# A change to a kernel

A Trainium2 kernel in Tile. Each change is traced through the code before it is run; then its result is given, and at the end why.

## The inputs

From the reference program:

~~~python
D_MODEL = 1024
BATCH = 1
SEQ = 512
DEPTH = 2
N_MIXERS = 4
RMS_EPS = 1e-6
LN_EPS = 1e-5
NEG_INF = -1e30
BIG = 1e9
D_FF = -(-8 * D_MODEL // (3 * 256)) * 256
CONV_WIDTH = 31
NSA_HEAD_DIM = 64
NSA_HEADS = D_MODEL // NSA_HEAD_DIM
NSA_KV_GROUPS = 4
NSA_CMP_BLOCK = 32
NSA_CMP_STRIDE = 16
NSA_SLC_BLOCK = 64
NSA_TOP_N = 16
NSA_LOCAL_BLOCKS = 2
NSA_WINDOW = 512
NSA_Q_CHUNK = 32
NSA_PROJ = NSA_HEADS * NSA_HEAD_DIM + 6 * NSA_KV_GROUPS * NSA_HEAD_DIM + 3 * NSA_HEADS
ROPE_THETA = 500000.0
ROPE_DIMS = NSA_HEAD_DIM // 4
S5_GROUP = 16
S5_STATE = 64
S5_N_GROUPS = D_MODEL // S5_GROUP
POOL_WINDOWS = (2, 4, 8, 16)
POOL_GROUP = D_MODEL // len(POOL_WINDOWS)
kernel_name = 'hybrid_conv_nsa_s5_pool_trunk'
~~~

The reference program's inputs, by name, type and shape:

~~~text
x: float32 [1, 512, 1024]
positions: int32 [512]
norm_mix: float32 [2, 1024]
norm_ffn: float32 [2, 1024]
ffn_w_in: float32 [2, 1024, 5632]
ffn_w_out: float32 [2, 2816, 1024]
conv_w_in: float32 [1, 1024, 2048]
conv_b_in: float32 [1, 2048]
conv_w_dw: float32 [1, 31, 1024]
conv_b_dw: float32 [1, 1024]
conv_ln_g: float32 [1, 1024]
conv_ln_b: float32 [1, 1024]
conv_w_out: float32 [1, 1024, 1024]
nsa_w_in: float32 [1, 1024, 2608]
nsa_q_gain: float32 [1, 64]
nsa_k_gain: float32 [1, 3, 64]
nsa_cmp_pos: float32 [1, 2, 32, 64]
nsa_cmp_w1: float32 [1, 2, 2048, 64]
nsa_cmp_b1: float32 [1, 2, 64]
nsa_cmp_w2: float32 [1, 2, 64, 64]
nsa_w_out: float32 [1, 1024, 1024]
s5_lam_re: float32 [0, 64, 64]
s5_lam_im: float32 [0, 64, 64]
s5_log_step: float32 [0, 64]
s5_b_re: float32 [0, 64, 64, 16]
s5_b_im: float32 [0, 64, 64, 16]
s5_c_re: float32 [0, 64, 16, 64]
s5_c_im: float32 [0, 64, 16, 64]
s5_d: float32 [0, 1024]
s5_w_glu: float32 [0, 1024, 2048]
s5_b_glu: float32 [0, 2048]
pool_w: float32 [0, 4, 256, 256]
pool_scale: float32 [0, 1024]
~~~

## The kernel

This version passes the check below. Parts that the changes do not touch are left out, as marked.

~~~python
import math
from contextlib import ExitStack
import numpy as np
import concourse.bass as bass
import concourse.tile as tile
from concourse import mybir
from concourse._compat import with_exitstack
F32 = mybir.dt.float32
F32R = mybir.dt.float32r
BF16 = mybir.dt.bfloat16
I32 = mybir.dt.int32
AF = mybir.ActivationFunctionType
ALU = mybir.AluOpType
AX = mybir.AxisListType
PSUM = bass.MemoryType.PSUM
P = 128
T = 512
D = 1024
NK = 8
# ... lines 20 to 22 left out
TAPS = 31
# ... lines 24 to 29 left out
V_BA, V_BG, V_BDW, V_LNG, V_LNB = 32, 40, 48, 56, 64
# ... lines 31 to 34 left out
C_CADD = 128
C_CMUL = C_CADD + 256
NCST = C_CMUL + 128
N_MASK = 0
N_VM = 128
N_SEL = N_VM + 256
N_ST = N_SEL + 64
N_E = N_ST + 12
NNSA = N_E + 768
DVE_CONV = (0, 2, 3)
POOL_CONV = (1,)
# ... lines 46 to 58 stand in the diff
WARM0 = 10
WARMS = {"t": 2, "r": 5}
ROOT_AT = (8, 21)
LOW_LAG = 3
QV_ORDER = (0, 1, 2, 3, 4, 5, 6, 7, 8, 9)
VW = (304, 256)
NSA_HOOKS = ("", "", "a", "b", "", "", "", "lc")
Q_MID = {0: ("oa", "kz"), 1: ("ob",), 2: ("k0", "k1", "cm", "kr"), 4: ("s2", "qz", "m", "v3"), 5: ("qr",),
         6: ("s3", "v4"), 7: ("s4", "v5")}
Q_END = {0: ("ka",), 1: ("kc",), 2: ("k2", "k3", "v2"), 3: ("k4", "k5"), 4: ("qa",), 5: ("o",),
         7: ("p", "p0")}
VHOOKS = (((("s5", "p1"), "z1", (), ("zr", "z2")), (("p4", "p5", "p6"), (), (), ()),
           ((), (), (), ("p2", "p3", "p7"))),
          (((), (), "S0", "S1"), ("S2", "S3", ("S4", "p8"), "S5"), ((), "S6", "S7", ())))
EVAC_V = ((1, 3), (1, 3))
ATT = {
    "PE": "S03 f2:2 f11:2 f10:2 a S00 S02 S13 C:2 b S01 c S10 f01:1 f00:1 O2:2 O1:2 O3:2 O0:2 d S12 S11",
    "DVE": "a b R12:1 R11:1 R03 Ef11:2 R00 r12:1 R02 Ef10:2 c r10:1 R01 R13 r02 R10 L:3 d r00",
    "ACT": "X13:1 Ef2:2 X12:1 a b X10:1 c H:3 X11:1 X03 X00 X02 X01 d Ef01:1 Ef00:1",
# ... lines 78 to 82 left out
FFN_H = ((1, 1), (2, 2))
NREG = 4
NST = NF - NREG
# ... lines 86 to 98 left out
OUT_SUMS = ((2, 3, (2,)), (3, 3, (2, 0)), (5, 3, (2, 0, 1)), (6, 0, (2,)))
# ... lines 100 to 105 left out
def _two_pi_pieces():
    rest, out = 2.0 * math.pi, []
    for _ in range(4):
# ... lines 109 to 116 left out
def trunk(ctx: ExitStack, tc: tile.TileContext, A, out):
    nc = tc.nc
    cst = ctx.enter_context(tc.tile_pool(name="cst", bufs=1))
    xp = ctx.enter_context(tc.tile_pool(name="xp", bufs=1))
    wp = ctx.enter_context(tc.tile_pool(name="wp", bufs=3))
    tp = ctx.enter_context(tc.tile_pool(name="tp", bufs=2))
    hx = [ExitStack()]
    hps = [hx[0].enter_context(tc.tile_pool(name="hp", bufs=1, reuse_waits="tile"))]
    cnt = [0]
    def nm(s):
        cnt[0] += 1
        return f"{s}_{cnt[0]}"
# ... lines 129 to 171 left out
    raws, raw_dma, split, los = {}, {}, {}, set()
    pin = {}
    def after(a, b):
        if b is not None:
            tc.add_manual_dep(a.ins, b.ins.name, mybir.DependencyInfo(
                mybir.DependencyClass.NoSync, mybir.DependencyReason.DATA), reason="order")
        return a
    state = {"next": 0, "end": 18}
    hold = [False]
# ... lines 181 to 184 left out
    def w_dma(i, eng=None):
        if i in raws or i >= len(units):
            return
        ap, cols = units[i]
        t = wp.tile([P, 1024], F32, tag="wr", name=f"wr{i}")
        raw_dma[i] = parted(after((eng or nc.sync).dma_start(t[:, :cols], ap), state.get("behind")))
        raws[i] = t
    def w_hi(i):
        if i in split or i >= len(units):
            return
        w_dma(i)
        cols = units[i][1]
        hi = wp.tile([P, 1024], F32R, tag="wh", name=f"wh{i}", bufs=2)
        lo = wp.tile([P, 1024], F32R, tag="wl", name=f"wl{i}", bufs=2)
        state["wh"] = parted(after(nc.scalar.activation(hi[:, :cols], raws[i][:, :cols], AF.Copy), pin.get(AF)))
        split[i] = (hi, lo)
    def w_lo(i=None):
        i = state["next"] if i is None else i
        if i in los or i not in split:
            return
        cols = units[i][1]
        hi, lo = split[i]
        parted(after(nc.vector.tensor_tensor(lo[:, :cols], raws[i][:, :cols], hi[:, :cols], ALU.subtract), pin.get(ALU)))
        los.add(i)
# ... lines 209 to 231 left out
    cb = cx0.enter_context(tc.tile_pool(name="cb", bufs=1, side="right"))
    ph = cb.tile([P, NPH], F32, name="ph")
# ... lines 234 to 239 left out
    def v(col, n=1):
        return vec[:, col:col + n]
    ones1 = cst.tile([P, 1], F32, name="ones1")
    nc.gpsimd.memset(ones1, 1.0 / D)
    onesb = cst.tile([P, P], F32, name="onesb")
# ... lines 245 to 248 left out
        held(nc.tensor.matmul(ps, wh, xh, start=first, stop=False))
        held(nc.tensor.matmul(ps, wh, xl, start=False, stop=False))
        held(nc.tensor.matmul(ps, wl, xh, start=False, stop=last))
# ... lines 252 to 256 left out
        for _ in range(3):
# ... lines 258 to 267 left out
    def warm(ps, n, behind=None):
        for _ in range(n):
            after(nc.tensor.matmul(ps.rearrange("p (a b) -> p a b", a=4), zb,
                                   zb[:, None, :].to_broadcast([P, 4, P]), start=True, stop=True), behind)
    hh, hl = [None] * NK, [None] * NK
    def split_hi(m, gcol):
        hh[m] = hps[0].tile([P, T], F32R, tag=f"hh{m}", name=nm(f"hh{m}"))
        parted(nc.scalar.activation(hh[m], x[m], AF.Copy, scale=v(gcol + m)))
    def split_lo(m, gcol):
        hl[m] = hps[0].tile([P, T], F32R, tag=f"hl{m}", name=nm(f"hl{m}"))
# ... lines 278 to 292 left out
        ps = pool.tile([P, T], F32, tag=tag, name=nm("ssq"))
# ... lines 294 to 300 left out
    def norm_b(r, pool, tag):
        ps2 = pool.tile([P, T], F32, tag=tag, name=nm("rbc"))
        for t in range(4):
            held(nc.tensor.matmul(ps2[:, t * P:(t + 1) * P], r[:, t:t + 1].to_broadcast([P, P]), ident,
                                  start=True, stop=True))
        R = tp.tile([P, T], F32, tag="Rb", name=nm("Rb"), bufs=1)
        nc.scalar.activation(R, ps2, AF.Copy)
        return R
    def proj_start(pool, tag, xh, xl, hooks=None, pre=None, low_last=False):
        hooks = hooks or {}
        pss = [pool.tile([P, T], F32, tag=tag, name=nm("pp")) for _ in range(4)]
        if pre:
            pre(0)
        for i in range(4):
            wh, wl = next_w()
            for k2 in range(2):
                k = 2 * i + k2
                if pre and k + 1 < NK:
                    pre(k + 1)
                for m in range(4):
                    c = slice(k2 * T + m * P, k2 * T + (m + 1) * P)
                    if low_last:
                        first, last = k == 0, k == NK - 1
                        kept = tc.keep_in_program_order
                        kept(nc.tensor.matmul(pss[m], wh[:, c], xh[k], start=first, stop=False))
                        kept(nc.tensor.matmul(pss[m], wl[:, c], xh[k], start=False, stop=False))
                        if m < 3:
                            continue
                        for n in range(4):
                            c = slice(k2 * T + n * P, k2 * T + (n + 1) * P)
                            kept(nc.tensor.matmul(pss[n], wh[:, c], xl[k], start=False, stop=last))
                        continue
                    mm3(pss[m], wh[:, c], wl[:, c], xh[k], xl[k], k == 0, k == NK - 1)
                    if (k, m) in hooks:
                        hooks[k, m]()
                if k2 == 0:
                    w_lo()
# ... lines 338 to 362 stand in the diff
                kept = tc.keep_in_program_order
                kept(nc.tensor.matmul(ps, wh[:, c], xh[k], start=k == 0, stop=False))
                kept(nc.tensor.matmul(ps, wh[:, c], xl[k], start=False, stop=False))
                kept(nc.tensor.matmul(ps, wl[:, c], xh[k], start=False, stop=k == NK - 1))
            else:
                mm3(ps, wh[:, c], wl[:, c], xh[k], xl[k], k == 0, k == NK - 1)
            if k == 3:
                w_lo()
                if mid:
                    mid()
        return ps
    angles = [tc.dram_tile([P, T], F32, name=nm("angle")) for _ in range(2)]
    def rope_tables(new, follow):
        pos = new(I32)
        pf, n, sinT, cosT = (new(F32) for _ in range(4))
# ... lines 378 to 381 left out
        yield lambda: follow(nc.gpsimd.dma_start(pos, A["positions"].partition_broadcast(P)))
        yield g("tensor_copy", pf, pos)
        yield g("tensor_scalar", pf, pf, v(V_INVF), None, ALU.mult)
        yield g("tensor_scalar", n, pf, 1.0 / (2.0 * math.pi), big, ALU.mult, ALU.add)
        yield g("tensor_scalar", n, n, -big, None, ALU.add)
        for c in _two_pi_pieces():
            yield g("scalar_tensor_tensor", pf, n, -c, pf, ALU.mult, ALU.add)
        yield g("tensor_scalar", pf, pf, lim, -lim, ALU.min, ALU.max)
        yield lambda: (follow(nc.scalar.activation(sinT, pf, AF.Sin)), follow(nc.scalar.activation(n, pf, AF.Abs)),
                       follow(nc.scalar.activation(cosT, n, AF.Sin, bias=halfpi, scale=-1.0)))
        yield g("tensor_scalar", sinT, sinT, v(V_SGN), None, ALU.mult)
        yield lambda: (nc.gpsimd.dma_start(angles[0], cosT), nc.gpsimd.dma_start(angles[1], sinT))
    def conv_module():
        with ExitStack() as cx:
            cp = cx.enter_context(tc.tile_pool(name="cp", bufs=1, side="right"))
            ct = cx.enter_context(tc.tile_pool(name="ct", bufs=2, side="right"))
            pa = cx.enter_context(tc.tile_pool(name="pa", bufs=1, space=PSUM))
            px = ExitStack()
            pm = px.enter_context(tc.tile_pool(name="pm", bufs=4, space=PSUM))
            pc = px.enter_context(tc.tile_pool(name="pc", bufs=2, space=PSUM))
            warm(pc.tile([P, T], F32, tag="pc", name="warm"), WARM0)
            u = [cp.tile([P, 32 + T], F32, tag=f"u{i}", name=f"u{i}") for i in range(NK)]
            for i in range(NK):
                nc.gpsimd.memset(u[i][:, :32], 0.0)
            vch = [t[:, 32:] for t in u]
            vt = [None] * NK
            band = {}
            def load_band(j):
                t = cp.tile([P, 320, 16], F32, tag="bd", bufs=BAND_BUFS, name=f"bd{j}")
                for h in range(2):
                    tc.keep_in_program_order(nc.gpsimd.dma_start(t[:, 160 * h:160 * h + 160], A["bands"][j, :, 160 * h:160 * h + 160]))
                band[j] = t
            pend = [pm.tile([P, T], F32, tag="pm", name=nm("pp")) for _ in range(2)]
            pe = tc.keep_in_program_order
            hold[0] = True
            def square(k):
                pe(nc.scalar.activation(vch[k], x[k], AF.Square))
            def gather(a, b):
                pe(nc.vector.tensor_tensor(vch[a], vch[a], vch[b], ALU.add))
            for i in range(NK // 2):
                a, b = 2 * i, 2 * i + 1
                split_hi(a, V_NM0)
                if i == 3:
                    split_hi(b, V_NM0)
                    w_hi(i)
                else:
                    w_hi(i)
                    split_hi(b, V_NM0)
                split_lo(a, V_NM0)
                if i == 3:
                    split_lo(b, V_NM0)
                    w_lo(i)
                else:
                    w_lo(i)
                    split_lo(b, V_NM0)
                state["next"] += 1
                for k in range(i, i + 4):
                    w_dma(k)
                if i == 2:
                    load_tables()
                wh, wl = split[i]
                for w, z, k in (((wh, hh, a), (wh, hl, a), (wl, hh, a), (wh, hh, b), (wl, hh, b), (wh, hl, b)) if i < 3
                                else ((wh, hh, a), (wh, hh, b), (wh, hl, a), (wh, hl, b), (wl, hh, a), (wl, hh, b))):
                    for m in range(2):
                        c = slice(k % 2 * 256 + m * P, k % 2 * 256 + (m + 1) * P)
                        pe(nc.tensor.matmul(pend[m], w[:, c], z[k], start=k == 0 and w is wh and z is hh,
                                            stop=k == NK - 1 and z is (hh if w is wl else None) and i == 3))
            for k in range(6):
                square(k)
            w_hi(4)
            square(6)
            square(7)
            w_hi(5)
# ... lines 455 to 458 left out
            gather(0, 4)
            w_lo(4)
            gather(0, 6)
            gather(0, 7)
            w_lo(5)
            hold[0] = False
            acc = vch[0]
            held = ct.tile([P, 1], F32, name="held", bufs=1)
            tc.keep_in_program_order(nc.gpsimd.tensor_copy(held, hl[NK - 1][:, :1]))
            for n in range(BAND_BUFS):
                load_band(n)
# ... lines 470 to 535 stand in the diff
                        taps.pop(0)()
            def views():
                z = tc.dram_tile([8, P, 64], F32, name=nm("swap"))
                return z.rearrange("r p t -> p r t"), z.rearrange("r (c g) t -> (r c) g t", g=8)
            def conv_pe_load(i):
# ... lines 541 to 585 stand in the diff
            def ln_shift(i):
# ... lines 587 to 615 stand in the diff
                ce, q, n = sh["g", PE_CONV[j]]
                for g0 in range(0, 8, n):
# ... lines 618 to 626 stand in the diff
                ps = pm.tile([P, 4, 2, 2, 32], F32, tag="pm", name="lnrt")
                for b in range(4):
                    w = nc.tensor.transpose(ps[:, b].rearrange("p a b c -> p (a b c)"),
                                            rows[:, 2 * b:2 * b + 2].rearrange("p a t -> p (a t)"), ident)
                last["pe"] = w
                st = sh["st"] = ct.tile([P, 2, 4], F32, name="st4", bufs=1)
                nc.vector.tensor_reduce(st, ps[:, :, :, :, 0].rearrange("p t h e -> p e t h"), AX.X, ALU.add)
            def ln_rows():
                red = ct.tile([P, 64], F32, name="red", bufs=1)
                nc.vector.tensor_reduce(red, sh["G"].rearrange("p g t -> p t g"), AX.X, ALU.add)
                ps = pa.tile([P, 8], F32, tag="pst", name="lnpt", bufs=1)
                for o in range(2):
                    w = nc.tensor.matmul(ps[64 * o:64 * o + 64], red, ph[:, 32 + 8 * o:40 + 8 * o], start=True, stop=True)
                st = sh["st"]
                nc.vector.tensor_tensor(st, st, ps.rearrange("p (e b) -> p e b", e=2), ALU.add)
                mean, msq = st[:, 0], st[:, 1]
                def spread(z, tag):
                    pb = pa.tile([P, T], F32, tag=tag, name=nm("lnb"), bufs=1)
                    for b in range(4):
                        w = nc.tensor.matmul(by_phase(pb)[:, 2 * b:2 * b + 2], z[:, b:b + 1].to_broadcast([P, P]),
# ... lines 647 to 649 left out
                warm(sh["w"], WARMS["t"], w)
                var = ct.tile([P, 4], F32, name="var4", bufs=1)
                nc.vector.scalar_tensor_tensor(var, mean, -1.0, mean, ALU.mult, ALU.mult)
                nc.vector.tensor_tensor(var, var, msq, ALU.add)
                nc.vector.tensor_scalar(var, var, 0.0, LN_EPS, ALU.max, ALU.add)
                t = ct.tile([P, 4], F32, name="sd4", bufs=1)
                rs = ct.tile([P, 4], F32, name="rs4", bufs=1)
                nc.scalar.activation(t, var, AF.Sqrt)
                nc.vector.reciprocal(rs, t)
                nc.vector.scalar_tensor_tensor(t, rs, -0.5, rs, ALU.mult, ALU.mult)
                nc.vector.tensor_tensor(t, t, var, ALU.mult)
                sh["end"] = nc.vector.scalar_tensor_tensor(rs, t, 1.5, rs, ALU.add, ALU.mult)
                rb, w = spread(rs, "pa")
# ... lines 663 to 728 stand in the diff
            w_lo(18)
            rs, mr = ln_rows()
            px.close()
            po = cx.enter_context(tc.tile_pool(name="po", bufs=6, space=PSUM, reuse_waits="tile"))
            ah, al = [], []
            chain = {sh["end"].ins.engine: sh["end"]}
            def kept(z):
                chain[z.ins.engine] = after(z, chain.get(z.ins.engine))
                return z
            def ln_low(i):
                h_, l_, y = box[i]
                kept(nc.vector.tensor_tensor(l_, y, h_, ALU.subtract))
            def ln_out(i):
                if i in PE_CONV:
                    vch[i] = cp.tile([P, T], F32, tag="c", bufs=4, name=f"c{i}")
                    kept(nc.vector.tensor_tensor(by_phase(vch[i]), vt[i], by_phase(mr), ALU.subtract))
                else:
                    kept(nc.vector.tensor_tensor(vch[i], vch[i], mr, ALU.subtract))
                pin[ALU] = kept(nc.vector.tensor_tensor(vch[i], vch[i], rs, ALU.mult))
                y = ct.tile([P, T], F32, tag="A", bufs=3, name=f"lny{i}")
                if i == 0:
                    box["a"] = [cp.tile([P, NK, T], F32R, tag="bd", bufs=BAND_BUFS, name=f"a{s}") for s in range(2)]
                h_, l_ = (z[:, i, :] for z in box["a"])
                for z in (h_, y):
                    pin[AF] = kept(nc.scalar.activation(z, vch[i], AF.Silu, scale=v(V_LNG + i), bias=v(V_LNB + i)))
                box[i] = h_, l_, y
                ah.append(h_)
                al.append(l_)
                if i:
                    ln_low(i - 1)
                if i == NK - 1:
                    ln_low(i)
            box = {}
            pss = proj_start(po, "po", ah, al, pre=ln_out, low_last=True)
            state["behind"] = None
            pin.clear()
            acc = new_acc()
            follow = dict(chain) | {last["pool"].ins.engine: last["pool"]}
            def table(dt):
                return cp.tile([P, 8, 68], dt, tag="uf", bufs=len(PE_CONV), name=nm("tab")).rearrange(
                    "p a b -> p (a b)")[:, :T]
            tables = list(rope_tables(table, lambda z: after(z, follow[z.ins.engine])))
            for m in range(NK):
                ps = pss[m] if m < 4 else proj_tile(po, "po", ah, al)
                nc.vector.tensor_tensor(x[m], x[m], ps, ALU.add)
                finish_x(m, V_NF0, acc, nc.vector)
                for _ in range(3 if m > 2 else 0):
                    if tables:
                        tables.pop(0)()
            assert not tables
        return acc
    def ffn(acc, gnext, layer):
        gcol = (V_NF0, V_NF1)[layer]
        H = T // 2
        pe = tc.keep_in_program_order
        with ExitStack() as cx:
            fp = cx.enter_context(tc.tile_pool(name="fp", bufs=1, side="right", reuse_waits="tile"))
            ft = cx.enter_context(tc.tile_pool(name="ft", bufs=1, side="right", reuse_waits="tile"))
            pm = cx.enter_context(tc.tile_pool(name="fpm", bufs=6, space=PSUM, reuse_waits="tile"))
            pa = cx.enter_context(tc.tile_pool(name="fpa", bufs=2, space=PSUM, reuse_waits="tile"))
            so = cx.enter_context(tc.tile_pool(name="so", bufs=1, side="right", reuse_waits="tile"))
# ... lines 790 to 793 left out
            def norm_1():
                with tc.high_priority(offset=200):
                    box["r"] = norm_a(acc, pa, "pa")
                pin[ALU] = state["root"]
            def norm_2():
                box["R"] = norm_b(box["r"], pa, "pa")
            hold[0] = "pe"
            pss = proj_start(pm, "pm", hh, hl, {FFN_H[0]: norm_1, FFN_H[1]: norm_2})
            hold[0] = False
            pin.clear()
            R = box["R"]
# ... lines 805 to 818 left out
                    ys[f] = hps[0].tile([P, T], F32, tag=f"h{'hl'[k // NK]}{k % NK}", name=nm("y"))
# ... lines 820 to 856 left out
            S, S2, raw, part = {}, {}, {}, {}
# ... lines 858 to 864 left out
            def s_base(k, u, eng=None):
                p, q_, _ = OUT_SUMS[k]
                n = "S6" if p == 6 else "S"
                if k == 0 and u < 3:
                    sums[n, u] = so.tile([P, 2 * T], F32, tag="S", bufs=3, name=nm("So"))[:, :UC]
# ... lines 870 to 872 left out
            def s_more(k, u):
                p, _, qs = OUT_SUMS[k]
                pe(nc.gpsimd.dma_start(sums["S6" if p == 6 else "S", u], quarter(layer, qs[-1], u)[0], accum_op=ALU.add))
            def s_pre(n):
                if n < NST:
                    S[n] = so.tile([P, 2 * T], F32, tag="S", bufs=3, name=nm("S"))
# ... lines 879 to 906 left out
            def block(ps, w, k, o, wide, first, last):
                wh, wl = w
# ... lines 909 to 924 left out
            def bank():
                return pm.tile([P, T], F32, tag="pm", name=nm("st"))
# ... lines 927 to 942 left out
            def pair(n, prev):
                q = dict(n=n, a=bank())
                last = n == NST - 1
# ... lines 946 to 992 left out
                    mids.append(proj_tile(pm, "pm", fixed=True))
# ... lines 994 to 1006 left out
            hps[0] = hx[0].enter_context(tc.tile_pool(name="hp", bufs=1, reuse_waits="tile"))
# ... lines 1008 to 1013 left out
            pss, w = {}, next_w(False)
            def plain(w, blocks, k0=0):
                wh, wl = w
                for k, (m, f) in enumerate(blocks, k0):
                    if m not in pss:
                        pss[m] = bank() if m < 3 else pa.tile([P, T], F32, tag="pa", name=nm("st"))
# ... lines 1020 to 1033 left out
            def half(h, i, t):
# ... lines 1035 to 1069 left out
                hi = wp.tile([P, 1024], F32R, tag="wh", name=nm("soh"), bufs=2)
                lo = wp.tile([P, 1024], F32R, tag="wl", name=nm("sol"), bufs=2)
                pe(nc.scalar.activation(hi[:, :n], z, AF.Copy))
                return (hi, lo), lambda: pe(nc.vector.tensor_tensor(lo[:, :n], z, hi[:, :n], ALU.subtract))
            AD, B = {}, {}
# ... lines 1075 to 1101 left out
            todo = {}
            def at(key, *fs):
                todo.setdefault(key, []).extend(fs)
# ... lines 1105 to 1190 left out
    def nsa(acc, gnext):
# ... lines 1192 to 1199 left out
        def pool(cxx, name, bufs, **kw):
            return cxx.enter_context(tc.tile_pool(name=name, bufs=bufs, **kw))
# ... lines 1202 to 1232 left out
        def rs_a(ps, spread=True):
# ... lines 1234 to 1246 left out
            pt = p2.tile([P, 4, n], F32, tag="p2", name=nm("qat"))
# ... lines 1248 to 1265 left out
            py = p2.tile([P, T], F32, tag="p2", name=nm("qyt"))
# ... lines 1267 to 1277 left out
        p2 = pool(p2x, "ap2", 3, space=PSUM, reuse_waits="tile")
# ... lines 1279 to 1289 left out
        kr = [qk.tile([P, 16, 2, 32], F32, tag="S", name=f"kr{c}", bufs=3) for c in range(2)]
# ... lines 1291 to 1299 left out
        box = {}
        def norm_1():
            box["r"] = norm_a(acc, p2, "p2", epsa)
        def norm_2():
            box["R"] = norm_b(box["r"], p2, "p2")
# ... lines 1305 to 1311 left out
        pss = proj_start(px, "px", hh, hl, nsa_hooks())
        rt, R = box["r"], box["R"]
        def to_cmp(c, a):
            return kr[c][:, :, a, :].rearrange("p q n -> p n q")
        def cmp_move(c):
            kb[c] = qk.tile([P, 8, 2, 66], F32, tag="S", name=f"kb{c}", bufs=3)
            for par in range(2):
                nc.gpsimd.dma_start(kb[c][:, :, par, 64:], A["cpos"][:, c])
                for o in range(2):
                    src = kr[c][par * 64:par * 64 + 64].rearrange("p (q o) a n -> p q o (a n)", o=2)[:, :, o, :]
# ... lines 1322 to 1408 left out
            z = p2.tile([P, 65], F32, tag="p2", name=nm("z"))
# ... lines 1410 to 1435 left out
                pks = [p2.tile([P, DH], F32, tag="p2", name=nm("pk")) for _ in range(1 + c)]
# ... lines 1437 to 1465 left out
        fixed = [False]
        def kept(z):
            return tc.keep_in_program_order(z) if fixed[0] else z
        def q_pair(p):
# ... lines 1470 to 1484 left out
            def low(jj):
                z = own["l", jj] = qk.tile([P, T], F32R, tag="q2", name=nm("ql"), bufs=Q2B)
                kept(nc.vector.tensor_tensor(z, oT[2 * p + jj], own["h", jj], ALU.subtract))
                S = qk.tile([P, 1088], F32R, tag="S", name=nm("St"), bufs=3)
# ... lines 1489 to 1527 left out
            def sums():
# ... lines 1529 to 1532 left out
                r0 = 2 * (p % 2)
# ... lines 1534 to 1544 left out
            def part_hi():
                ph = q3[1].tile([P, T], F32R, tag="pch", name=nm("pch"))
                kept(nc.scalar.activation(ph, box["pct"], AF.Copy))
                pcT[p] = (ph,)
            def part_lo():
                ph, = pcT[p]
# ... lines 1551 to 1605 left out
        gates = ap_.tile([P, 4, 48], F32, name="gates")
        def v_mm(hf, wn, pst, k0, n, w, hooks):
            wh, wl = wn
            both = w > 256
            for t in range(4):
                for k in range(k0, k0 + n):
# ... lines 1612 to 1614 left out
                    sp = k == NK - 1 and (both or t % 2 == 1)
# ... lines 1616 to 1621 left out
                ends = hf == 0 and k0 + n == NK
# ... lines 1623 to 1668 left out
        def run(*zs):
            for z in zs:
                if isinstance(z, tuple):
                    run(*z)
                elif z in extra:
                    extra[z]()
# ... lines 1675 to 1681 left out
        def sigm():
            g2 = gates.rearrange("p a b -> p (a b)")
# ... lines 1684 to 1704 left out
        pv = pool(pvx, "apv", 1, space=PSUM, **rw)
# ... lines 1706 to 1709 left out
        def begin(j, par, br):
            n = 2 * j + br - 1
            U = dict(j=j, par=par, br=br)
# ... lines 1713 to 1715 left out
        def rows(U, t):
            if t == 0:
                return U["P0"]
            if "P" not in U:
                U["P"] = q3[(2 * U["j"] + U["br"] - 1) % 2].tile([P, 1280 - P], F32, tag="Pm", name=nm("Pm"), bufs=2)
            return U["P"][:, offs(t):offs(t) + P * (t + 1)]
        n_s = [0]
        def score_mm(U, t, V=None):
# ... lines 1724 to 1727 left out
            ps = pS[len(pS) > 1 and n_s[0] % 3 == 0].tile([P, T], F32, tag="S", name=nm("S"))
# ... lines 1729 to 1737 left out
        def score_max(U, t, V=None):
            for u in (U, V) if t == 0 else (U,):
                kept(nc.vector.tensor_tensor_reduce(rows(u, t), u.pop(("ps", t)), mask[:, T - P * (t + 1):],
                                                    rq[u["j"] // 4][:, t, 2 * (u["j"] % 4) + u["par"]:][:, :1],
                                                    3e38, ALU.add, ALU.min, u["mx"][:, t:t + 1]))
        def score_exp(U, t, V=None):
# ... lines 1744 to 1769 left out
            pt = box[f] = p2.tile([P, T], F32, tag="p2", name=nm("T"))
# ... lines 1771 to 1787 left out
        def compressed(j):
            o = ob[j] = (p2, pO)[j % 2].tile([P, T], F32, tag="O", name=nm("O"), bufs=1)
            o_left[j] = 8
            ph, pl = pcT[j // 2]
# ... lines 1792 to 1813 left out
        U = {}
# ... lines 1815 to 1821 left out
        def core(work):
# ... lines 1823 to 1830 left out
            for w in range(1, last_w + 1):
                for e, q in ATT.items():
                    for z in q.split():
                        z, _, lag = z.partition(":")
# ... lines 1835 to 1915 left out
        pvs = [pv.tile([P, T], F32, name=nm("pv")) for _ in range(2)]
# ... lines 1917 to 1923 left out
        fixed[0] = hold[0] = True
# ... lines 1925 to 1932 left out
        fixed[0] = hold[0] = False
# ... lines 1934 to 1978 left out
    ph = np.zeros((P, NPH), np.float32)
# ... lines 1980 to 2013 left out
        o["ph"][:, PH_B + 8 * n:PH_B + 8 * n + 8] = np.tile(bdw[i], (8, 1))
# ... lines 2015 to 2020 left out
        for ph in range(8):
# ... lines 2022 to 2047 left out
        gate, up = t[r::2], t[r + 1::2]
# ... lines 2049 to 2090 left out
~~~

## The check

Each version is built for the chip and then run in the instruction-level simulator with its race detector on. The run must end, and the outputs must be finite and agree with the reference within bounds. A version can fail by a data race, a semaphore race, a deadlock, NaN or inf, wrong values, a read of memory that it has not written, or a refusal by the build. The simulator fills memory that was never written with NaN and refuses most reads of bytes that still belong to an earlier tile. Tile gives a tile its slot at its first write; tiles of one tag take their slots in the order in which the code first writes them, while other ready work may be reordered; a deadlock over slots is found when the kernel is built. The race detector takes semaphore waits and drains, with what follows from them, as order. Queue order serves between TensorE's matmuls and transposes, except in the row-tile case below; on another engine it does not order a compute instruction's write after an earlier compute instruction's read, whatever the distance. It also counts as data races, when nothing orders them, two engines on one PSUM bank and 32-partition quadrant, reads included; two matmuls from different row tiles of one tiling mode into one bank and quadrant; and two Pool instructions in which different Q7 cores both read or both write the same 16 partitions, the cores being counted from each operand's start partition. A wait on an engine's compute instruction covers its earlier compute instructions. Most reads of SBUF or PSUM bytes last written under another tensor's name are refused, padding included.

## Change 1, to the kernel above

~~~diff
--- before.py
+++ after.py
@@ -46,13 +46,19 @@
 PE_CONV = (4, 5, 6, 7)
 SHARED = {2: 9, 3: 13}
 SHIFTED = (3,)
-TAPS_AT = {2: (4, 3), 3: (4, 3), 4: (4, 3), 5: (4, 3), 6: (4, 3), 7: (4, 3)}
 LN_ORDER = (0, 1, 2, 3)
 BAND_BUFS = 3
 SPLIT = {7: 2}
 EH = 2
-CONV_AT = {4: ("s", "d3"), 6: ("n0",), 7: ("n1", "c4"),
-           8: ("w", "c5", "c6", "p", "m0", "m1", "g0", "g1", "n2", "n3", "c7", "m2", "m3", "t", "g2", "g3")}
+TILES = {
+    3: "W D1 w D3",
+    4: "G W H w S U A4 D3", 5: "W A3 D2 w D4",
+    6: "G W H w S U A4 D3", 7: "W A3 D2 w D4",
+    8: "G W H w S U p2 p3 A4 D3", 9: "W A3 D2 w D4",
+    10: "G W H w S U A4 D3", 11: "W s A3 D2 w b D4",
+    12: "G W H w S U A4 D3", 13: "W A3 D2 w D4 c4",
+    14: "G W H w S U A4 e4 D3 l3", 15: "W n0 A3 D2 w D4"}
+TAIL = ("W G H S U w c5 A4 D3 e5 c6 n1 D6 A4 D1 e6 B j2 n2 m0 m1 g0 g1 c7 D3 c7.1 A4 D3 e7 c7.2 e7.1 D2 j3 n3 c7.3 e7.2 e7.3 B m2 m3 t g2 g3")
 NLN = len(LN_ORDER)
 PH_B = 48
 NPH = PH_B + 8 * len(PE_CONV)
@@ -338,25 +344,10 @@
                 if k in hooks:
                     hooks[k]()
         return pss
-    def proj_tile(pool, tag, xh=None, xl=None, mid=None, fixed=False, each=None):
+    def proj_tile(pool, tag, xh=None, xl=None, mid=None, fixed=False):
         xh, xl = xh or hh, xl or hl
         ps = pool.tile([P, T], F32, tag=tag, name=nm("pp"))
         wh, wl = next_w()
-        if fixed == "lag":
-            todo = []
-            for k in range(NK + LOW_LAG):
-                if k >= LOW_LAG:
-                    todo.append((wl, xh, k - LOW_LAG))
-                if k < NK:
-                    todo += [(wh, xh, k), (wh, xl, k)]
-            for n, (w, z, k) in enumerate(todo):
-                tc.keep_in_program_order(nc.tensor.matmul(ps, w[:, k * P:(k + 1) * P], z[k], start=n == 0,
-                                                          stop=n == len(todo) - 1))
-                if n == len(todo) // 2:
-                    w_lo()
-                if each:
-                    each(n + 1)
-            return ps
         for k in range(NK):
             c = slice(k * P, (k + 1) * P)
             if fixed:
@@ -470,66 +461,98 @@
             R = None
             last = {}
             def norm_1():
-                hold[0] = True
                 last["r"] = norm_a(acc, pa, "pa")
-                hold[0] = False
             def norm_2():
                 nonlocal R
-                hold[0] = True
                 R = norm_b(last["r"], pa, "pa")
-                hold[0] = False
-            def glu(i, pA, pG):
-                gr = ct.tile([P, T], F32, tag="A", bufs=3, name=f"gr{i}")
-                y = nc.vector.tensor_tensor(gr, pG, R, ALU.mult)
-                last["glu_act"] = nc.scalar.activation(gr, gr, AF.Sigmoid, bias=v(V_BG + i))
-                ar = pA
-                after(nc.vector.tensor_tensor(ar, pA, R, ALU.mult), y)
+            pss = {}
+            gates = {}
+            def tile(n, each=None):
+                ps = pss[n] = pm.tile([P, T], F32, tag="pm", name=nm("pp"))
+                wh, wl = split[n + 2]
+                todo = []
+                for k in range(NK + LOW_LAG):
+                    if k >= LOW_LAG:
+                        todo.append((wl, hh, k - LOW_LAG))
+                    if k < NK:
+                        todo += [(wh, hh, k), (wh, hl, k)]
+                for m, (w, z, k) in enumerate(todo):
+                    pe(nc.tensor.matmul(ps, w[:, k * P:(k + 1) * P], z[k], start=m == 0, stop=m == len(todo) - 1))
+                    if each:
+                        each(m + 1)
+            def gate(i):
+                gates[i] = ct.tile([P, T], F32, tag="A", bufs=3, name=f"gr{i}")
+                pe(nc.vector.tensor_tensor(gates[i], pss[2 * i + 1], R, ALU.mult))
+            def sigmoid(i):
+                pe(nc.scalar.activation(gates[i], gates[i], AF.Sigmoid, bias=v(V_BG + i)))
+            def linear(i):
+                pe(nc.vector.tensor_tensor(pss[2 * i], pss[2 * i], R, ALU.mult))
+            def gated(i):
+                ar, gr = pss[2 * i], gates[i]
                 if i in PE_CONV:
                     dst = u[i][:, 32:].rearrange("p (r t) -> p t r", r=8)
                     ar, gr = (z.rearrange("p (t r) -> p t r", r=8) for z in (ar, gr))
                 else:
                     dst = u[i][:, 32:]
-                last["glu"] = nc.vector.scalar_tensor_tensor(dst, ar, v(V_BA + i), gr, ALU.add, ALU.mult)
+                pe(nc.vector.scalar_tensor_tensor(dst, ar, v(V_BA + i), gr, ALU.add, ALU.mult))
+                if i in PE_CONV:
+                    ups[i] = conv_pe_load(i)
+                elif i in POOL_CONV:
+                    conv_pool(i)
             def wtap(i, j):
                 return wdw[:, i * TAPS + j:i * TAPS + j + 1]
             def conv_dve(i):
-                c = pc.tile([P, T], F32, tag="pc", name=f"cv{i}")
+                n = TAPS - SHARED.get(i, 0)
+                c = [pc.tile([P, T], F32, tag="pc", name=f"cv{i}{e}") for e in range(2)]
+                src = lambda j: u[i][:, 2 + j:2 + j + T]
                 if i in SHIFTED:
                     b = ct.tile([P, T], F32, tag="ptap", name=nm("bs"), bufs=1)
-                    nc.scalar.activation(b, sh["s"], AF.Identity, scale=-1.0, bias=v(V_BDW + i))
-                    z = nc.vector.scalar_tensor_tensor(c, u[i][:, 2:2 + T], wtap(i, 0), b, ALU.mult, ALU.add)
+                    pe(nc.scalar.activation(b, sh["s"], AF.Identity, scale=-1.0, bias=v(V_BDW + i)))
+                    pe(nc.vector.scalar_tensor_tensor(c[0], src(0), wtap(i, 0), b, ALU.mult, ALU.add))
                 else:
-                    z = nc.vector.tensor_scalar(c, u[i][:, 2:2 + T], wtap(i, 0), v(V_BDW + i), ALU.mult, ALU.add)
-                after(z, last.get("dve"))
-                n = TAPS - SHARED.get(i, 0)
-                for j in range(1, n):
-                    dst = vch[i] if j == TAPS - 1 else c
-                    last["dve"] = nc.vector.scalar_tensor_tensor(dst, u[i][:, 2 + j:2 + j + T], wtap(i, j), c,
-                                                                 ALU.mult, ALU.add)
-                if i in SHARED:
-                    parts[i] = c
+                    pe(nc.vector.tensor_scalar(c[0], src(0), wtap(i, 0), v(V_BDW + i), ALU.mult, ALU.add))
+                yield
+                pe(nc.vector.tensor_scalar(c[1], src(1), wtap(i, 1), None, ALU.mult))
+                yield
+                half = ct.tile([P, T], F32, tag="half", name=f"half{i}", bufs=2)
+                end = (n - 2) // 2 * 2 + 1
+                for j in range(2, n):
+                    dst = half if j == end else vch[i] if j == TAPS - 1 else c[j % 2]
+                    pe(nc.vector.scalar_tensor_tensor(dst, src(j), wtap(i, j), c[j % 2], ALU.mult, ALU.add))
+                    yield
+                    if j == (n - 2 if n == TAPS else n - 1):
+                        pe(nc.vector.tensor_tensor(c[0] if n == TAPS else half, c[0], half, ALU.add))
+                        yield
+                parts[i] = half
                 vt[i] = vch[i]
+            def conv_dve_all():
+                for i in DVE_CONV:
+                    yield from conv_dve(i)
+            dve_taps = conv_dve_all()
             taps, parts = [], {}
             def conv_pool(i, j0=0):
-                c = cp.tile([P, T], F32, tag="pacc", bufs=2, name=nm("pv"))
+                box = {}
                 whole = i in POOL_CONV
                 def one(j):
+                    if j == j0:
+                        box["c"] = cp.tile([P, T], F32, tag="pacc", bufs=2, name=nm("pv"))
+                    c = box["c"]
                     z = c if j == j0 else ct.tile([P, T], F32, tag="tap", bufs=4, name=nm("tap"))
                     src, w = u[i][:, 2 + j:2 + j + T], wtap(i, j)
                     if j == j0 and whole:
-                        y = nc.scalar.activation(z, src, AF.Identity, scale=w, bias=v(V_BDW + i))
+                        pe(nc.scalar.activation(z, src, AF.Identity, scale=w, bias=v(V_BDW + i)))
                     else:
-                        y = nc.scalar.activation(z, src, AF.Copy, scale=w)
-                    for z_ in (last.get("tap"), last.get("glu_act"), state["wh"]):
-                        after(y, z_)
-                    last["tap"] = y
+                        pe(nc.scalar.activation(z, src, AF.Copy, scale=w))
                     if j > j0:
                         dst = vch[i] if whole and j == TAPS - 1 else c
-                        last["pool"] = after(nc.gpsimd.tensor_tensor(dst, c, z, ALU.add), last.get("pool"))
+                        last["pool"] = pe(nc.gpsimd.tensor_tensor(dst, c, z, ALU.add))
                     if j == TAPS - 1 and not whole:
-                        after(nc.vector.tensor_tensor(vch[i], parts[i], c, ALU.add), last.get("uf"))
+                        ends[i] = c
                 taps.extend(lambda j=j: one(j) for j in range(j0, TAPS))
                 vt[i] = vch[i]
+            ends = {}
+            def join(i):
+                pe(nc.vector.tensor_tensor(vch[i], parts[i], ends[i], ALU.add))
             def some_taps(n):
                 for _ in range(n):
                     if taps:
@@ -541,45 +564,50 @@
                 f = cp.tile([P, 8, 68], F32, tag="uf", bufs=len(PE_CONV), name=f"uf{i}")
                 nc.gpsimd.memset(f[:, :, :4], 0.0)
                 chan, phase = views()
-                nc.sync.dma_start(chan, u[i][:, 32:].rearrange("p (r t) -> p r t", r=8))
-                last["load"] = nc.sync.dma_start(f[:, :, 4:], phase)
+                pe(nc.sync.dma_start(chan, u[i][:, 32:].rearrange("p (r t) -> p r t", r=8)))
+                last["load"] = pe(nc.sync.dma_start(f[:, :, 4:], phase))
                 return f
             backs = []
             def send_backs():
                 while backs:
-                    last["back"] = after(nc.sync.dma_start(*backs.pop(0)), last["load"])
-            def conv_pe(j, i, f):
-                ce = f[:, :, 4:]
-                chan, phase = views()
-                nb = cp.tile([P, 8, 64], F32, tag="c", bufs=4, name=f"nb{i}")
-                nc.gpsimd.tensor_tensor(
-                    nb, ph[:, PH_B + 8 * j:PH_B + 8 * j + 8].unsqueeze(2).to_broadcast([P, 8, 64]),
-                    sh["sp"][:, None, :].to_broadcast([P, 8, 64]), ALU.subtract)
+                    last["back"] = pe(nc.sync.dma_start(*backs.pop(0)))
+            def bias(j):
+                nb[j] = cp.tile([P, 8, 64], F32, tag="c", bufs=4, name=f"nb{j}")
+                pe(nc.gpsimd.tensor_tensor(
+                    nb[j], ph[:, PH_B + 8 * j:PH_B + 8 * j + 8].unsqueeze(2).to_broadcast([P, 8, 64]),
+                    sh["sp"][:, None, :].to_broadcast([P, 8, 64]), ALU.subtract))
+            nb, cps, ways = {}, {}, {}
+            def conv_pe(j, i, f, part=0):
                 n = SPLIT.get(i, 8)
-                for g0 in range(0, 8, n):
-                    ps = pm.tile([P, n, 64], F32, tag="pm", name=f"cpe{i}")
+                for g0 in (n * part,):
+                    ps = cps[i, g0] = pm.tile([P, n, 64], F32, tag="pm", name=f"cpe{i}")
                     for g in range(n):
                         for s in range(5):
                             for e in range(EH):
                                 m = 8 // EH
                                 b = (5 * (g0 + g) + s) * 8 + m * e
                                 w = band[j][:, b:b + m, :].rearrange("p a b -> p (a b)")
-                                last["conv"] = nc.tensor.matmul(
+                                pe(nc.tensor.matmul(
                                     ps[e * 64:e * 64 + 16 * m, g, :], w, f[:, g0 + g, 4 - s:68 - s],
-                                    start=s == 0, stop=s == 4)
+                                    start=s == 0, stop=s == 4))
+            def conv_out(j, i, f, part=0):
+                ce = f[:, :, 4:]
+                n = SPLIT.get(i, 8)
+                if part == 0:
+                    ways[i] = views()
+                chan, phase = ways[i]
+                for g0 in (n * part,):
                     gs = slice(g0, g0 + n)
-                    z = last["uf"] = nc.vector.tensor_tensor(ce[:, gs], ps, nb[:, gs], ALU.add)
-                    nc.sync.dma_start(phase[:, gs], ce[:, gs])
-                    y = nc.scalar.activation(nb[:, gs], ce[:, gs], AF.Square)
+                    z = pe(nc.vector.tensor_tensor(ce[:, gs], cps[i, g0], nb[j][:, gs], ALU.add))
+                    pe(nc.sync.dma_start(phase[:, gs], ce[:, gs]))
+                    y = pe(nc.scalar.activation(nb[j][:, gs], ce[:, gs], AF.Square))
                     if j == len(PE_CONV) - 1 and g0 == 0:
                         last["evac"] = {ALU: z, AF: y}
-                if j + BAND_BUFS < len(PE_CONV):
-                    load_band(j + BAND_BUFS)
+                if n * (part + 1) < 8:
+                    return
                 vt[i] = u[i][:, 32:].rearrange("p (r t) -> p r t", r=8)
                 backs.append((vt[i], chan))
-                if len(ups) == len(PE_CONV):
-                    send_backs()
-                sh["g", i] = ce, nb, n
+                sh["g", i] = ce, nb[j], n
             sh = {}
             def by_phase(z):
                 return z.rearrange("p (t r) -> p r t", r=8)
@@ -587,29 +615,27 @@
                 ps = pa.tile([P, T], F32, tag="pa", name="shift")
                 few = ct.tile([P, P], F32, name="few", bufs=1)
                 nc.gpsimd.memset(few, 1.0 / P)
-                nc.tensor.matmul(ps, few, vt[i], start=True, stop=True)
+                pe(nc.tensor.matmul(ps, few, vt[i], start=True, stop=True))
                 s = ps
                 s2 = cp.tile([P, 8, 64], F32, tag="c", bufs=4, name="s2")[:16]
-                nc.scalar.activation(s2, by_phase(ps[:16]), AF.Copy)
+                pe(nc.scalar.activation(s2, by_phase(ps[:16]), AF.Copy))
                 z = tc.dram_tile([8, 16, 64], F32, name=nm("swap"))
-                nc.sync.dma_start(z.rearrange("r c t -> c r t"), s2)
+                pe(nc.sync.dma_start(z.rearrange("r c t -> c r t"), s2))
                 sp = cp.tile([P, 64], F32, name="sp")
-                nc.sync.dma_start(sp, z.rearrange("r c t -> (r c) t"))
+                pe(nc.sync.dma_start(sp, z.rearrange("r c t -> (r c) t")))
                 sh["s"], sh["sp"] = s, sp
             def ln_stat(i):
                 if i not in SHIFTED:
-                    after(nc.vector.tensor_tensor(vch[i], vt[i], sh["s"], ALU.subtract), last["glu"])
+                    pe(nc.vector.tensor_tensor(vch[i], vt[i], sh["s"], ALU.subtract))
                 q = ct.tile([P, T], F32, tag="A", name=f"lsq{i}", bufs=3)
-                z = nc.scalar.activation(q, vch[i], AF.Square)
-                after(z, last["glu_act"])
+                pe(nc.scalar.activation(q, vch[i], AF.Square))
                 return q
             def ln_sum(n, q):
                 if n == 0:
                     sh["ps"] = pa.tile([P, T], F32, tag="pst", name="lnst", bufs=1)
                 for e, z in enumerate((vch[LN_ORDER[n]], q)):
                     r0 = 64 * (n % 2) + 32 * e
-                    z = nc.tensor.matmul(sh["ps"][r0:r0 + 32], onesb[:, :32], z, start=n < 2, stop=n >= NLN - 2)
-                    last["pe"] = after(z, last["conv"])
+                    last["pe"] = pe(nc.tensor.matmul(sh["ps"][r0:r0 + 32], onesb[:, :32], z, start=n < 2, stop=n >= NLN - 2))
             def ph_sum(j):
                 if j == 0:
                     sh["G"] = pm.tile([P, 8, 64], F32, tag="pm", name="lng")
@@ -618,9 +644,8 @@
                     gs = slice(g0, g0 + n)
                     for e, z in enumerate((ce, q)):
                         r0 = 64 * (j % 2) + 32 * e
-                        z = nc.tensor.matmul(sh["G"][r0:r0 + 32, gs], ph[:, :32], z[:, gs], start=j < 2,
-                                             stop=j >= len(PE_CONV) - 2 and g0 + n == 8)
-                        last["pe"] = after(z, last["conv"])
+                        last["pe"] = pe(nc.tensor.matmul(sh["G"][r0:r0 + 32, gs], ph[:, :32], z[:, gs], start=j < 2,
+                                                         stop=j >= len(PE_CONV) - 2 and g0 + n == 8))
             def ln_tok():
                 rows = ct.tile([P, 8, 64], F32, tag="ptap", name="rows", bufs=1)
                 nc.scalar.activation(rows, by_phase(sh["ps"]), AF.Copy)
@@ -663,66 +688,77 @@
                 warm(sh["w"], WARMS["r"], w)
                 return rb, mb
             ups = {}
-            def after_glu(i):
-                if i in PE_CONV:
-                    ups[i] = conv_pe_load(i)
-                else:
-                    if i in POOL_CONV:
-                        conv_pool(i)
-                        return
-                    if i not in SHIFTED:
-                        conv_on_v(i)
-            def conv_on_v(i):
-                with tc.high_priority(offset=-100000):
-                    conv_dve(i)
-                if i in SHARED:
-                    conv_pool(i, TAPS - SHARED[i])
-            def at(i):
-                for z in CONV_AT.get(i, ()):
-                    if z == "s":
+            def run(tokens, n):
+                for t in tokens.split():
+                    t, _, part = t.partition(".")
+                    z, k, part = t[0], int(t[1:] or -1), int(part or 0)
+                    i = n // 2 - 1
+                    if z == "W":
+                        w_hi(n + 3)
+                    elif z == "w":
+                        w_lo(n + 3)
+                        if n < 15:
+                            w_dma(n + 6)
+                    elif z == "G":
+                        gate(i)
+                    elif z == "S":
+                        sigmoid(i)
+                    elif z == "H":
+                        linear(i)
+                    elif z == "U":
+                        gated(i)
+                    elif z == "A":
+                        some_taps(k)
+                    elif z == "D":
+                        for _ in range(k):
+                            if next(dve_taps, 0) == 0:
+                                break
+                    elif z == "s":
                         ln_shift(LN_ORDER[0])
+                    elif z == "b":
+                        for j in range(len(PE_CONV)):
+                            bias(j)
+                    elif z == "j":
+                        join(k)
                     elif z == "p":
-                        some_taps(len(taps))
-                    elif z[0] == "d":
-                        conv_on_v(int(z[1:]))
+                        conv_pool(k, TAPS - SHARED[k])
+                    elif z == "r":
+                        for m in range(18, 21):
+                            w_dma(m)
+                    elif z == "c":
+                        conv_pe(PE_CONV.index(k), k, ups[k], part)
+                    elif z == "l":
+                        load_band(k)
+                    elif z == "e":
+                        conv_out(PE_CONV.index(k), k, ups[k], part)
+                    elif z == "B":
+                        send_backs()
+                    elif z == "n":
+                        sh["n", k] = ln_stat(LN_ORDER[k])
+                    elif z == "m":
+                        ln_sum(k, sh["n", k])
+                    elif z == "g":
+                        ph_sum(k)
                     elif z == "t":
                         ln_tok()
-                    elif z == "w":
-                        sh["w"] = pc.tile([P, T], F32, tag="pc", name="warm")
-                    elif z[0] == "n":
-                        sh[z] = ln_stat(LN_ORDER[int(z[1:])])
-                    elif z[0] == "m":
-                        ln_sum(int(z[1:]), sh["n" + z[1:]])
-                    elif z[0] == "g":
-                        ph_sum(int(z[1:]))
                     else:
-                        c = int(z[1:])
-                        conv_pe(PE_CONV.index(c), c, ups[c])
-            for i in range(1, NK):
-                def gated():
-                    glu(i - 1, *pend)
-                    after_glu(i - 1)
-                def norms(n):
-                    if n == ROOT_AT[0]:
-                        norm_1()
-                    if n == ROOT_AT[1]:
-                        norm_2()
-                        gated()
-                pA = proj_tile(pm, "pm", each=norms if i == 1 else None, fixed="lag" if i == 1 else False)
-                if i > 1:
-                    gated()
-                some_taps(TAPS_AT.get(i, (0, 0))[0])
-                pG = proj_tile(pm, "pm", fixed="lag" if i == 1 else False)
-                some_taps(TAPS_AT.get(i, (0, 0))[1])
-                pend = (pA, pG)
-                at(i)
-            glu(NK - 1, *pend)
-            after_glu(NK - 1)
+                        raise ValueError(t)
+            def norms(n):
+                if n == ROOT_AT[0]:
+                    norm_1()
+                if n == ROOT_AT[1]:
+                    norm_2()
+                    run("G S H U", 2)
+            pss.update(enumerate(pend))
+            hold[0] = True
+            for n in range(2, 2 * NK):
+                tile(n, norms if n == 2 else None)
+                run(TILES.get(n, ""), n)
+            state["next"] = 18
             state["end"] = len(units)
-            for k in range(18, 21):
-                w_dma(k)
-                after(raw_dma[k], last["load"])
-            at(8)
+            run(TAIL, 2 * NK)
+            hold[0] = False
+            sh["w"] = pc.tile([P, T], F32, tag="pc", name="warm")
             state["behind"] = last["back"]
             pin.update(last["evac"])
             w_hi(18)
~~~

### Trace

1. The hunks, in order.
- Constants: `TAPS_AT` and `CONV_AT` go; token strings `TILES` (n = 3..15) and `TAIL` come.
- `proj_tile`: loses `each` and the "lag" branch.
- Projection and GLU: `tile(n)` writes `pm` banks from `split[n + 2]`. GLU becomes `gate`, `sigmoid`, `linear`, `gated`.
- `conv_dve`: a generator over two `pc` banks plus a new tag `half` (2 slots, 4 KiB).
- `conv_pool`: allocates `pacc` lazily; the final add moves to `join`.
- `conv_pe`: split into `bias`, `conv_pe`, `conv_out`; `load_band(3)` becomes token `l3`.
- `ln_shift`, `ln_stat`, `ln_sum`, `ph_sum`: `after` edges become `pe`.
- Driver: `run` replaces the loop; units 18 and 19 are split early; `sh["w"]` comes after `TAIL`.

2. Weights. Is every `split[n + 2]` made before its tile? Units 4 and 5 are split before the loop and serve tiles 2 and 3. At n=3, `w_hi(n + 3)` makes 6 for tile 4; at n=8 it makes 11 for tile 9; at n=14, 17 for tile 15; at n=15, 18; in `TAIL` (n=16), 19. With two `wh` slots, unit n+3 replaces n+1, whose last reader is tile n-1, already emitted. `wl` goes the same way. For `wr` (3 slots), `w_dma(n + 6)` follows `w_lo(n + 3)`, which ends that unit's raw tile. Lines 455 to 458 are left out, so a prefetch of 7 and 8 there is unseen. Without one, `w_hi` calls `w_dma(i)` itself: order 9, 7, 10, 8, where 8 can take the slot that `w_lo(7)` freed. Neither case waits on something later. The later `w_hi(18)` and `w_lo(18)` return through `if i in split` and `if i in los`. The body of `next_w` is left out; the printed state it starts from is `next` = 18 with both splits ready.

3. `pm` has four slots. Tiles 0 and 1 are `pend`; tile 2 makes three. `todo` has 8*3 = 24 entries, so `norms(8)` and `norms(21)` are both reached; at 21 `run("G S H U", 2)` uses i=0, that is `pss[1]` and `pss[0]`. Tile 3 makes at most four, and tile 4 takes a slot freed by `gate(0)`. For an even n, n-2, n-1 and n are live until `G`, and n-2 and n until `U`. The tight place is `c4` at n=13: 12, 13, `c4`, then tile 14 makes four. Does tile 15 starve? The run at n=14 has `G`, `H`, `U` (i=6) and `e4` before tile 15, freeing three. In `TAIL`, `c5` and `c6` pass through, then `G` from `g0` stays with at most `c7` and `c7.1`, or their successors. No slot wait points forward.

4. DVE taps. `conv_dve(0)`: n=31, `end` = 29. Even taps go to `c[0]` up to 28; tap 29 writes `half` from `c[1]`; then `c[0] = c[0] + half`; tap 30 writes `vch[0]` from `c[0]`. All 31 taps and the bias are counted once. For i=2, n=22, `end` = 21: tap 21 writes `half`, and at j = n-1 `half = c[0] + half`. For i=3, n=18, `end` = 17, likewise. Each instruction reads at most one PSUM tensor, which the Trainium skill's PSUM page requires of VectorE. Tap 30 writes in place over `u[0][:, 32:]` at the same offsets that it reads.

5. Does the generator's pace meet its consumers? It yields 32, 23 and 19 times, so `vt[0]` is set by pull 33, `parts[2]` by pull 56 and `parts[3]` by pull 75. Running pulls after n=3..15: 4, 7, 13, 16, 22, 25, 31, 34, 40, 43, 49, 52, 58. `s` at n=11 reads `vt[0]` after 34 pulls, so it exists. Conv 2 starts at pull 33 (n=10), and `u[2]` came at n=6. Conv 3 starts at pull 56 (n=15), after `u[3]` at n=8 and `sh["s"]` at n=11. In `TAIL`: D3 61, D6 67, D1 68, then `j2`; D3 71, D3 74, D2 reaches 75, whose default 0 breaks the loop after `parts[3]` is stored. Then `j3`. It is enough. A yield gives None, and `None == 0` is false, so no early break.

6. ScalarE/Pool taps: 31 + 9 + 13 = 53. Cumulative `A` counts are 28 after n=11, 32 after n=12, 42 after n=15, then 46, 50 and 54. Conv 1 ends at n=12, before `n1`. Conv 2 ends at tap 40 in n=15, before `j2`. Conv 3 ends under the third `A4`, before `j3`, so `ends[3]` exists. `pacc` has two slots: conv 3's first tap is number 41 at n=15, when conv 1's accumulator is already free; it need not wait for `join(2)`.

7. Joins overwrite `vch[i]`, a view of `u[i]`. Can a tap still read the old `u[2]`? All DVE and ScalarE taps of 2 are emitted before `j2`, so the tracked dependencies order the write. `half` has two slots: `half3` takes `half0`'s, whose last reader was conv 0.

8. Tag `A`, three slots: `lsq0` (n=15), `gr7`, `lsq1`, `lsq2`, with `m0` only after `n2`. Four tiles before the first release of `lsq0`? `gr7` ends at `U`, before `n1` and `n2`. Even a wait for `lsq0`'s slot would lead only to `m0`, which needs `vch[0]` and `lsq0` and stands behind `c5`/`c6` on TensorE; neither needs `n2`. No cycle.

9. `pc`, two slots: conv 2's pair follows conv 0's last read, conv 3's follows conv 2's `half` add, and the `warm` tile follows conv 3. `ln_tok` runs in `TAIL` before `sh["w"]` is set; its printed body does not touch `sh["w"]`. `warm(sh["w"], ...)` stands in `ln_rows`, later.

10. PE convolution. `l3` at n=14 takes `bd` slot 0, last read by `c4` at n=13; bands 1, 2 and 3 serve `c5`, `c6`, `c7`. `ups[4..7]` come from `gated` at n=10, 12, 14 and `TAIL`'s `U`, all before their `c`. `bias` at n=11 follows `s`, so `sp` is written. The four `nb` tiles and `s2` share four slots; `s2` ends with its store, ahead of `bias` in program order. `e7` writes `ce[:, 0:2]` while `c7.2` reads only groups 4 and 5; the padding columns 0..3 are not written by it. In each (g, e) group `start` at s=0 hits only finished columns of that bank, and the two e halves lie in different quadrants.

11. Statistics. `g0`, `g1` follow `e4`, `e5`; `g2`, `g3` follow `e6` and `e7.3`. Quadrants are 64*(j%2)+32*e, with `start` only for j < 2, so a second group in a quadrant adds without clearing. `last["evac"]` is set in `e7` part 0, `last["back"]` by `B`. The removed `last["conv"]`, `last["glu"]` and `last["uf"]` have no printed reader left.

12. PSUM bank sharing by engines: `sh["s"]` is read by ScalarE (`s2`, `bs`) and VectorE (`ln_stat`). Semaphores are generated, and same-bank accesses of two engines are serialized, so the `pe` edges only add order consistent with the emitted order. A cycle would need a slot wait pointing forward; steps 2, 3, 6, 8 and 9 found none. SBUF grows by 4 KiB; the total cannot be formed because the pools' other tiles are partly left out.

13. Weighing. No fault was met. The riskiest new access is `join(3)` reading `parts[3]` and `ends[3]`; it is closed by pull 75 in `D2` and tap 53 in the last `A4`, both before `j3`. Residual risk is in SBUF space and in the left-out `next_w`. The forecast is a pass.

Verdict before the run: it passes the check (chance of passing: 85 in 100).

### Result

The version passed the check.

## Why change 1 passed

A near version deadlocked:

~~~text
DeadlockException: Deadlock detected!
Tile cv31_1100 (needed by I-1104, InstTensorScalarPtr from kernel.py::515) is waiting for a slot of tag 'pc' of pool 'pc' (bufs=2); all of that tag's slots are held by cv20_742, cv30_1099.
If the tiles on a line above must be live at the same time, raise bufs= for their tag or give some of them another tag.
  line 2122, in kernel: with tile.TileContext(nc, schedule_with_timeline_sim=True) as tc:
~~~

From that version to this one:

~~~diff
--- before.py
+++ after.py
@@ -515,5 +515,5 @@
                 pe(nc.vector.tensor_scalar(c[1], src(1), wtap(i, 1), None, ALU.mult))
                 yield
-                half = ct.tile([P, T], F32, tag="half", name=f"half{i}", bufs=1)
+                half = ct.tile([P, T], F32, tag="half", name=f"half{i}", bufs=2)
                 end = (n - 2) // 2 * 2 + 1
                 for j in range(2, n):
@@ -522,7 +522,7 @@
                     yield
                     if j == (n - 2 if n == TAPS else n - 1):
-                        pe(nc.vector.tensor_tensor(c[0], c[0], half, ALU.add))
+                        pe(nc.vector.tensor_tensor(c[0] if n == TAPS else half, c[0], half, ALU.add))
                         yield
-                parts[i] = c[0]
+                parts[i] = half
                 vt[i] = vch[i]
             def conv_dve_all():
~~~

The tight place is tag `pc` with `bufs=2`. Conv 2 takes both slots, then conv 3 needs both, while conv 2's partial sum stays live until `join(2)`. VectorE order is fixed by `pe`: conv 3's first two taps are pulls 56 and 57, run at n=15, and `j2` stands in `TAIL` after pull 68.

The line that keeps it right is `pe(nc.vector.tensor_tensor(c[0] if n == TAPS else half, c[0], half, ALU.add))` with `parts[i] = half`. Conv 2's last use of `c[0]` is then pull 55, so both banks are free before conv 3.

The near version added into `c[0]` and kept `parts[i] = c[0]`. Its message fits: `cv31_1100` waits while `cv20_742` and `cv30_1099` hold the slots. `cv20` could end only at `join(2)`, ordered after the waiting tap; `cv30` needs later taps of the same generator. The deciding rule, a slot held until its tile's last use against a fixed engine order, comes from the code and the message.

The other hunk gives `half` two slots. By the printed order one might also do: conv 3 first writes `half` at pull 73, after `j2` (not run).

On a chip. No chip run of this version is shown, and a pass in the simulator leaves that open.

The trace in hindsight. The forecast was right. Step 9 decided it: "conv 3's follows conv 2's `half` add". Steps 4 and 5 supply the numbers. Recounted: 32, 23 and 19 yields, 58 pulls after n=15, `parts[3]` at pull 75, 53 Pool taps against 54 offered.

No step that bears on the outcome is false; step 1 slips in one detail, since `ln_shift` had no `after` edges and only gains `pe`.

Step 13 ranked `join(3)` as the riskiest access; the near run shows that the `pc` handover was the fragile one.

The result settles the doubts about SBUF space in step 12, and those about lines 455 to 458 and the body of `next_w` in step 2. Those points rested on left-out lines.

To carry over. When a change fixes an engine's program order and lets a partial result outlive its loop, check which tile carries it: its slot must not be one that a later tile of the tag needs before the consumer's place in that order.
